# A change to a kernel

A Trainium2 kernel in Tile. Each change is traced through the code before it is run; then its result is given, and at the end why.

## The inputs

From the reference program:

~~~python
D_MODEL = 1024
BATCH = 1
SEQ = 256
DEPTH = 2
GRID_W = 64
HEAD_DIM = 64
POOL_WIDTH = D_MODEL // 4
POOL_WINDOWS = (2, 4, 8, 16)
POOL_GROUP = POOL_WIDTH // len(POOL_WINDOWS)
RWKV_WIDTH = D_MODEL // 4
RWKV_HEADS = RWKV_WIDTH // HEAD_DIM
DECAY_LORA = 32
AAA_LORA = 32
GATE_LORA = 64
GN_EPS = 64e-5
RWKV_IN = 3 * RWKV_WIDTH + 2 * DECAY_LORA + 2 * AAA_LORA + GATE_LORA
ATTN_WIDTH = D_MODEL // 2
ATTN_HEADS = ATTN_WIDTH // HEAD_DIM
ATTN_KV_HEADS = ATTN_HEADS // 4
ATTN_KV_WIDTH = ATTN_KV_HEADS * HEAD_DIM
Q_BLOCK = 128
ROPE_THETA = 10000.0
QK_EPS = 1e-6
IN_WIDTH = POOL_WIDTH + RWKV_IN + ATTN_WIDTH + 2 * ATTN_KV_WIDTH
N_GROUPS = 4
EXPERTS_PER_GROUP = 8
N_EXPERTS = N_GROUPS * EXPERTS_PER_GROUP
TOP_K = 2
EXPERT_HIDDEN = D_MODEL // 2
MOE_BLOCK = 256
DEEPNORM_ALPHA = float((2 * DEPTH) ** 0.25)
DEEPNORM_BETA = float((8 * DEPTH) ** -0.25)
LN_EPS = 1e-5
kernel_name = "hybrid_pool_rwkv7_axialgqa_hiermoe_encoder"
~~~

The reference program's inputs, by name, type and shape:

~~~text
x: float32 [1, 256, 1024]
w_in: float32 [2, 1024, 1984]
mu_prev: float32 [2, 960]
mu_next: float32 [2, 960]
pool_w: float32 [2, 4, 64, 64]
pool_scale: float32 [2, 256]
rw_w0: float32 [2, 2, 256]
rw_w_up: float32 [2, 2, 32, 256]
rw_a0: float32 [2, 2, 256]
rw_a_up: float32 [2, 2, 32, 256]
rw_g_up: float32 [2, 64, 256]
rw_k_k: float32 [2, 256]
rw_k_a: float32 [2, 256]
rw_r_k: float32 [2, 4, 64]
rw_gn_g: float32 [2, 256]
rw_gn_b: float32 [2, 256]
q_norm: float32 [2, 64]
k_norm: float32 [2, 64]
w_o: float32 [2, 1024, 1024]
ln1_g: float32 [2, 1024]
ln1_b: float32 [2, 1024]
router_group: float32 [2, 1024, 4]
router_group_b: float32 [2, 4]
router_expert: float32 [2, 1024, 32]
router_expert_b: float32 [2, 32]
exp_gate: float32 [2, 32, 1024, 512]
exp_up: float32 [2, 32, 1024, 512]
exp_down: float32 [2, 32, 512, 1024]
ln2_g: float32 [2, 1024]
ln2_b: float32 [2, 1024]
~~~

## The kernel

This version passes the check below. Parts that the changes do not touch are left out, as marked.

~~~python
import math
from contextlib import ExitStack
import concourse.bass as bass
import concourse.tile as tile
from concourse import mybir
from concourse._compat import with_exitstack
F32 = mybir.dt.float32
I32 = mybir.dt.int32
U32 = mybir.dt.uint32
AF = mybir.ActivationFunctionType
OP = mybir.AluOpType
AX = mybir.AxisListType
DEPTH = 2
T = 256
D = 1024
HD = 64
NE = 32
CH = 64
ALPHA = float((2 * DEPTH) ** 0.25)
KAPPA = math.exp(-0.5)
LN_EPS = 1e-5
GN_EPS = 64e-5
QK_EPS = 1e-6
NCP = 36
C_UP = NCP
C_GUP = C_UP + 512
C_PW = C_GUP + 256
C_RT = C_PW + 128
C_BR = C_RT + 320
C_LN = C_BR + 40 + 256
C_TOT = C_LN + 32
K_ID, K_BLK, K_TRI, K_AM = 0, 128, 256, 384
K_LN = K_AM + 256
K_L16 = K_LN + 32
K_I32 = K_L16 + 128
K_BM = K_I32 + 32
K_IOTA = K_BM + 2
K_COS = K_IOTA + 64
K_SIN = K_COS + 128
K_RC = K_SIN + 128
K_TOT = K_RC + 512
PLAN = [1, 0, 1, 1, 3, 0, 1, 2, 0, 0, 1, 1, 1, 2, 1, 0, 1, 1, 0, 0, 1, 2, 2, 0, 1, 2, 0, 2, 0, 0, 0, 0, 4, 0, 1, 2, 3, 1, 0, 1, 1, 0, 0, 4, 0, 0, 1, 0, 0, 2, 0, 1, 1, 1, 1, 1, 2, 0, 2, 3]
CUT = 0
RING = 4
RING2 = 3
SETS_SIG = "sigmoid_and_others"
SETS_EXP = "natural_log_exp_and_others"
SETS_SILU = "silu_and_others"
@with_exitstack
def tile_encoder(ctx: ExitStack, tc: tile.TileContext, x_tok, x_t, w_a0, w_a1, w_b0, w_b1, w_o,
                 cols, ln_rows, consts, e_gate, e_up, e_down, out):
    nc = tc.nc
    V, A, G, PE = nc.vector, nc.scalar, nc.gpsimd, nc.tensor
    PSUM = bass.MemoryType.PSUM
    cp = ctx.enter_context(tc.tile_pool(name="const", bufs=1))
    wp = ctx.enter_context(tc.tile_pool(name="ring", bufs=RING))
    xp = ctx.enter_context(tc.tile_pool(name="x", bufs=2))
    ctx.enter_context(tc.manual_schedule())
    def x8(name):
        return xp.tile([128, 2, D], F32, name=name, tag="x8", bufs=2)
    def x8t(name):
        return xp.tile([128, 8, T], F32, name=name, tag="x8", bufs=2)
    def ring(src, n=4096):
        w = wp.tile([128, 4096], F32, name="w", tag="w", bufs=RING)
        nc.sync.dma_start(out=w[:, :n], in_=src)
        return w[:, :n]
    def load_cols(l, eng=None):
        t_ = cp.tile([128, C_TOT], F32, name="ly", tag="ly", bufs=1)
        (eng or nc.sync).dma_start(out=t_, in_=cols[l])
        return t_
# ... lines 71 to 73 left out
    P = load_cols(0, nc.scalar)
    kc = cp.tile([128, K_TOT], F32, name="kc")
    wa1 = ring(w_a1[0])
    nc.scalar.dma_start(out=kc, in_=consts)
    x = x8("x")
    ident = kc[:, K_ID:K_ID + 128]
    blk = kc[:, K_BLK:K_BLK + 128]
    tri = kc[:, K_TRI:K_TRI + 128]
    amask = [kc[:, K_AM + 128 * d:K_AM + 128 * d + 128] for d in range(2)]
    lmask = kc[:, K_LN:K_LN + 32]
    m16 = [kc[:, K_L16 + 64 * d:K_L16 + 64 * d + 64] for d in range(2)]
    eye32 = kc[:, K_I32:K_I32 + 32]
    bsel = kc[:, K_BM:K_BM + 2]
    iota = kc[:, K_IOTA:K_IOTA + 64]
    cosc = kc[:, K_COS:K_COS + 128].rearrange("p (i d) -> p i d", i=2)
    sinc = kc[:, K_SIN:K_SIN + 128].rearrange("p (i d) -> p i d", i=2)
    rcnt = kc[:, K_RC:K_RC + 512].rearrange("p (j t) -> p j t", j=2)
    A.preload_act_table_set(SETS_SIG)
    zero = cp.tile([128, 512], mybir.dt.bfloat16, name="zero")
    G.memset(zero, 0.0)
    eps = cp.tile([128, 6], F32, name="eps")
    for n, v in enumerate((LN_EPS, GN_EPS, QK_EPS, 16.0 * math.log(2.0), -0.5, 1.0)):
        G.memset(eps[:, n:n + 1], v)
    smask = cp.tile([128, 512], F32, name="smask")
    G.memset(smask, 1.0)
    G.memset(smask.rearrange("p (c t) -> p c t", t=64)[:, :, 0:1], 0.0)
    ones = cp.tile([128, 128], F32, name="ones")
    G.memset(ones, 1.0)
    TTf = []
    for d in range(2):
        t_ = cp.tile([128, 8, 64], F32, name=f"TTf{d}")
        G.memset(t_, 0.0)
        TTf.append(t_)
    eye64 = cp.tile([128, 64], F32, name="eye64")
    lnc = cp.tile([128, 376], F32, name="lnc")
    lnc = {"rt": lnc[:, 0:320].rearrange("p (k e) -> p k e", k=8), "br": lnc[:, 320:360],
           "g2": lnc[:, 360:368], "b2": lnc[:, 368:376]}
    def clear(ps):
        PE.matmul(ps, lhsT=zero[:, 0:128], rhs=zero, start=True, stop=False, skip_group_check=True)
    def acc(ps, lhsT, rhs):
        PE.matmul(ps, lhsT=lhsT, rhs=rhs, start=False, stop=True, skip_group_check=True)
    def mm(ps, lhsT, rhs, start=True, stop=True, pos=None):
        if pos is None:
            PE.matmul(ps, lhsT=lhsT, rhs=rhs, start=start, stop=stop)
        else:
            PE.matmul(ps, lhsT=lhsT, rhs=rhs, start=start, stop=stop, tile_position=pos)
    def rsqrt_act(dst, src, bias, scale=1.0):
        A.activation(dst, src, AF.Ln, bias=bias, scale=scale)
        A.activation(dst, dst, AF.Exp, scale=-0.5)
    def half(h2):
        return slice(64 * h2, 64 * h2 + 64)
    def quad(q4):
        return slice(32 * q4, 32 * q4 + 32)
    def ln_core(pool, v, i):
        st = pool.tile([128, 2, 6], F32, name="lnst", tag="lnst", bufs=2)
        for h in range(2):
            V.bn_stats(st[:, h], v[:, i, 512 * h:512 * h + 512])
        mv = pool.tile([128, 5], F32, name="lnmv", tag="lnmv", bufs=2)
        V.bn_aggr(mv[:, 0:2], st)
        V.tensor_scalar(mv[:, 2:3], mv[:, 1:2], LN_EPS, None, op0=OP.add)
        G.tensor_tensor(mv[:, 3:4], mv[:, 2:3], eps[:, 4:5], op=OP.pow)
        V.scalar_tensor_tensor(mv[:, 4:5], mv[:, 0:1], -1.0, mv[:, 3:4], op0=OP.mult, op1=OP.mult)
        A.activation(v[:, i, 512:], v[:, i, 512:], AF.Identity, scale=mv[:, 3:4], bias=mv[:, 4:5])
        V.tensor_scalar(v[:, i, 0:512], v[:, i, 0:512], mv[:, 0:1], mv[:, 3:4], op0=OP.subtract, op1=OP.mult)
    def mixer(mix, pr, P, lnc, x, xT, wA0, wA1, wB0, wB1, wo):
        def s2(shape, name):
            return mix.tile(shape, F32, name=name, tag="r", bufs=16)
        def s4(shape, name):
            return mix.tile(shape, F32, name=name, tag="s4", bufs=6)
        def s1(shape, name):
            return mix.tile(shape, F32, name=name, tag="s1", bufs=6)
        def c2(shape, name):
            return mix.tile(shape, F32, name=name, tag="c2", bufs=6)
        def tiny(shape, name, bufs=1):
            return mix.tile(shape, F32, name=name, tag=name, bufs=bufs)
        def bank(name):
            return pr.tile([128, 512], F32, name=name, tag="r", bufs=5)
        def bankc(name):
            return pr.tile([128, 512], F32, name=name, tag="c", bufs=3)
        def col(n, rows=128):
            return P[0:rows, n:n + 1]
        def proj(bk, w, off, rows=128):
            ps = bk("pj")[0:rows, 0:256]
            for k in range(8):
                mm(ps, w[:, k, off:off + rows], xT[:, k], start=(k == 0), stop=(k == 7))
            return ps
        c0 = tiny([128, 8], "c0")
        kac = tiny([128, 2], "kac")
        def shift(ps, dst, m, rows=128):
            A.activation(dst, ps, AF.Copy, scale=c0[0:rows, m:m + 1])
            V.scalar_tensor_tensor(dst[:, 1:], ps[:, :T - 1], col(m, rows), dst[:, 1:], op0=OP.mult, op1=OP.add)
            V.scalar_tensor_tensor(dst[:, :T - 1], ps[:, 1:], col(8 + m, rows), dst[:, :T - 1],
                                   op0=OP.mult, op1=OP.add)
        ypl = tiny([128, 2, T], "ypl")
        oT = tiny([128, 4, T], "oT")
        def side():
            PW = T + 16
            dts = []
            for j in range(2):
                u = tiny([128, PW], "pu")
                G.memset(u[:, 0:8], 0.0)
                G.memset(u[:, PW - 8:PW], 0.0)
                ps = bankc("pj")[:, 0:256]
                for k in range(8):
                    mm(ps, wB0[:, k, 128 * j:128 * j + 128], xT[:, k], start=(k == 0), stop=(k == 7))
                    if k == 3:
                        yield
                A.copy(u[:, 8:8 + T], ps)
                sa = tiny([128, PW], "psa")
                sbb = tiny([128, PW], "psb")
                G.tensor_tensor(sa[:, 1:PW], u[:, 0:PW - 1], u[:, 1:PW], op=OP.add)
                if j == 0:
                    G.tensor_tensor(sbb[64:128, 8:8 + T], sa[64:128, 7:7 + T], sa[64:128, 9:9 + T], op=OP.add)
                    G.tensor_copy(sbb[0:64, 8:8 + T], sa[0:64, 8:8 + T])
                else:
                    G.tensor_tensor(sbb[:, 2:PW - 1], sa[:, 1:PW - 2], sa[:, 3:PW], op=OP.add)
                    G.tensor_tensor(sa[:, 4:PW - 3], sbb[:, 2:PW - 5], sbb[:, 6:PW - 1], op=OP.add)
                    G.tensor_tensor(sbb[64:128, 8:8 + T], sa[64:128, 4:4 + T], sa[64:128, 12:12 + T], op=OP.add)
                    G.tensor_copy(sbb[0:64, 8:8 + T], sa[0:64, 8:8 + T])
                dt_ = tiny([128, T], "pd", 2)
                G.tensor_tensor(dt_, sbb[:, 8:8 + T], rcnt[:, j], op=OP.mult)
                G.tensor_tensor(dt_, dt_, u[:, 8:8 + T], op=OP.subtract)
                dts.append(dt_)
                yield
            qn_b = P[:, C_BR + 40:C_BR + 40 + 256].rearrange("p (a d) -> p a d", a=4)
            def trig(tab, n, name):
                t_ = tiny([128, 2, 64], name)
                G.tensor_tensor(t_, tab, qn_b[:, n:n + 1].to_broadcast([128, 2, 64]), op=OP.mult)
                return t_
            gck, gsk, gcq, gsq = trig(cosc, 2, "gck"), trig(sinc, 3, "gsk"), trig(cosc, 0, "gcq"), trig(sinc, 1, "gsq")
            def rope(ps, nh, gc, gs, i, name):
                p4 = ps.rearrange("p (h d) -> p h d", h=nh)
                o = c2([128, nh, 64], name)
                t2 = c2([128, nh, 64], name + "t")
                V.tensor_tensor(o, p4, gc[:, i:i + 1].to_broadcast([128, nh, 64]), op=OP.mult)
                for hf in range(2):
                    V.tensor_tensor(t2[:, :, 32 * hf:32 * hf + 32], p4[:, :, 32 - 32 * hf:64 - 32 * hf],
                                    gs[:, i:i + 1, 32 * hf:32 * hf + 32].to_broadcast([128, nh, 32]), op=OP.mult)
                G.tensor_tensor(o, o, t2, op=OP.add)
                return o
            def rms(ps, nh, name):
                sq_ = c2([128, nh, 64], name + "q")
                A.activation(sq_.rearrange("p h d -> p (h d)"), ps, AF.Square)
                ss = tiny([128, nh], name + "s", 2)
                V.tensor_reduce(ss, sq_, axis=AX.X, op=OP.add)
                rsqrt_act(ss, ss, eps[:, 2:3], scale=1.0 / HD)
                return ss
# ... lines 221 to 237 left out
            def q_tr(i):
                pt = bankc("pqt")
                for a in range(4):
                    PE.transpose(pt[:, 128 * a:128 * a + 128], qrs[i][:, 128 * a:128 * a + 128], ident)
                A.copy(qT[:, :, 128 * i:128 * i + 128], pt.rearrange("p (a t) -> p a t", a=4))
            for i in range(2):
# ... lines 244 to 250 left out
                rq.append(r_)
                qrs.append(rope(ps, 8, gcq, gsq, i, "qr").rearrange("p h d -> p (h d)"))
                yield
                if i == 0:
                    pkt = bankc("pkt")
                    for n in range(2):
                        PE.transpose(pkt[:, 128 * n:128 * n + 128], krs[n].rearrange("p h d -> p (h d)"), ident)
                    A.copy(kT, pkt[:, 0:256])
                    yield
            for j in range(2):
                ps = bankc("pl")
                for g in range(2):
                    mm(ps[half(g), 0:T], P[half(g), C_PW + 64 * j:C_PW + 64 * j + 64], dts[j][half(g)])
                A.activation(ypl[:, j], ps[:, 0:T], AF.Copy, scale=col(34 + j))
            yield
            q_tr(0)
            yield
            q_tr(1)
            yield
            rt = P[:, C_RT:C_RT + 320].rearrange("p (k e) -> p k e", k=8)
            rtb = c2([128, 8, 40], "rtb")
            def lcol(m):
                return P[:, C_LN + 8 * m:C_LN + 8 * m + 8].rearrange("p (k e) -> p k e", e=1).to_broadcast([128, 8, 40])
            G.tensor_tensor(lnc["rt"], rt, lcol(0), op=OP.mult)
            G.tensor_tensor(rtb, rt, lcol(1), op=OP.mult)
# ... lines 276 to 296 left out
            def norm_t(pr_, sm):
                V.reciprocal(sm, sm)
                for i in range(2):
                    V.tensor_scalar(pr_[:, i], pr_[:, i], sm[:, i:i + 1], None, op0=OP.mult)
                pt = bankc("ptp").rearrange("p (s t) -> p s t", s=2)
                for s in range(2):
                    for i in range(2):
                        PE.transpose(pt[:, s, 128 * i:128 * i + 128], pr_[:, i, 128 * s:128 * s + 128], ident)
                pT = c2([128, 2, T], "pT")
                A.copy(pT, pt)
                return pT
            def pv(a, pts):
                po = bankc("po")
                for s in range(2):
                    for u in range(2):
                        mm(po[half(u), 0:T], Va[:, s, 64 * u:64 * u + 64], pts[u][:, s], start=(s == 0), stop=(s == 1))
                A.copy(oT[:, a], po[:, 0:T])
            yT = [ypl[:, 0], ypl[:, 1]] + [oT[:, a] for a in range(4)]
            sc, pts = [], []
            au = [(a, u) for a in range(4) for u in range(2)]
            for n in range(len(au) + 2):
                if n < len(au):
                    sc.append(scores(*au[n]))
                    yield
# ... lines 321 to 329 left out
            for i in range(2):
                for h in range(2):
                    ps = bankc("wo")
                    for k in range(6):
                        mm(ps, yT[k][:, 128 * i:128 * i + 128], wo[h][:, k], start=(k == 0), stop=(k == 5))
                        if k in (1, 3):
                            yield
                    o_ = x[:, i, 512 * h:512 * h + 512]
                    V.scalar_tensor_tensor(o_, o_, ALPHA, ps, op0=OP.mult, op1=OP.add)
                    yield
        gen = side()
        plan = iter(PLAN)
        def fill(n=None):
            for _ in range(next(plan, 0) if n is None else n):
                next(gen, None)
        V.tensor_scalar(c0, P[:, 0:8], -1.0, 1.0, op0=OP.mult, op1=OP.add)
        V.tensor_sub(c0, c0, P[:, 8:16])
        V.tensor_scalar(kac, P[:, 26:28], -1.0, 1.0, op0=OP.mult, op1=OP.add)
        wdad = s1([128, T], "wdad")
        shift(proj(bank, wA0, 0), wdad, 0)
        gd = s1([64, T], "gd")
        shift(proj(bank, wA0, 128, 64), gd, 1, 64)
        tw = s1([128, T], "tw")
        A.activation(tw[0:64], wdad[0:64], AF.Tanh)
        A.copy(tw[64:128], wdad[64:128])
        sgd = s1([64, T], "sgd")
        A.activation(sgd, gd, AF.Sigmoid)
        kf = s2([128, 2, T], "kf")
# ... lines 358 to 375 left out
        for j in range(2):
            mm(psg[:, j], P[0:64, C_GUP + 128 * j:C_GUP + 128 * j + 128], sgd)
        sq = s2([128, 512], "sq")
        kkf = kk.rearrange("p j t -> p (j t)")
        A.activation(sq, kkf, AF.Square)
        rf = s2([128, 2, T], "rf")
        vf = s2([128, 2, T], "vf")
        pr_ = [proj(bank, wA1, 128 * j) for j in range(2)]
        gg = s2([128, 2, T], "gg_s")
        A.copy(gg, psg)
        pss = bank("pss")
        mm(pss, blk, sq)
        A.preload_act_table_set(SETS_EXP)
        fill()
        rn = s2([128, 512], "rn")
        ss_ = s2([128, 512], "ss")
        pin, pex, pinv, pall = [], [], [], []
        for d in range(2):
            L = sga[d].rearrange("p j t -> p (j t)")
            if d == 0:
                V.tensor_tensor_scan(L, smask, L, 0.0, op0=OP.mult, op1=OP.add)
                V.tensor_scalar(ss_, pss, 1e-24, None, op0=OP.max)
            else:
                V.tensor_tensor_scan(L[:, ::-1], smask, L[:, ::-1], 0.0, op0=OP.mult, op1=OP.add)
            L3 = L.rearrange("p (c t) -> p c t", t=64)
            Pp = mix.tile([128, 8, 65], F32, name="Pp", tag="Pp", bufs=2)
            o = 1 - d
            G.memset(Pp[:, :, 64 * d:64 * d + 1], 1.0)
            A.activation(Pp[:, :, o:o + 64], L3, AF.Exp, scale=-KAPPA)
            Pi = s2([128, 2, T], "Pi")
            A.activation(Pi.rearrange("p j t -> p (j t)"), L, AF.Exp, scale=KAPPA)
# ... lines 407 to 410 left out
            pa = tiny([128, 8], f"pall{d}")
            G.tensor_copy(pa, Pp[:, :, 64 * (1 - d)])
            pall.append(pa.rearrange("p (j c) -> p j c", j=2))
            pin.append(Pp[:, :, o:o + 64])
            pex.append(Pp[:, :, d:d + 64])
            pinv.append(Pi)
        for j in range(2):
            shift(pr_[j], rf[:, j], 4 + j)
        V.scalar_tensor_tensor(sq, sq, -0.5, ss_, op0=OP.mult, op1=OP.mult)
        V.scalar_tensor_tensor(rn, sq, 1.5, rn, op0=OP.add, op1=OP.mult)
# ... lines 421 to 423 left out
        ZR = [s4([128, 2, 2, T], "zr") for d in range(2)]
        Bt, Kt, khl = [], [], []
        for d in range(2):
            a = sga[2 + d]
            kh = s2([128, 2, T], "kh")
            for j in range(2):
                V.tensor_scalar(kh[:, j], a[:, j], col(26 + j), kac[:, j:j + 1], op0=OP.mult, op1=OP.add)
            V.tensor_tensor(ZR[d][:, 0].rearrange(ch4, t=64), kk.rearrange(ch4, t=64), pex[d], op=OP.mult)
            V.tensor_mul(a, kk, a)
            V.tensor_mul(a, a, pinv[d])
            Bt.append(a)
            G.tensor_tensor(ZR[d][:, 1].rearrange(ch4, t=64), rf.rearrange(ch4, t=64), pin[d], op=OP.mult)
            khl.append(kh)
        for d in range(2):
            G.tensor_tensor(khl[d], khl[d], kf, op=OP.mult)
            kt = s2([128, 2, T], "kt")
            G.tensor_tensor(kt, khl[d], pinv[d], op=OP.mult)
            Kt.append(kt)
        pv_ = [proj(bank, wA1, 256 + 128 * j) for j in range(2)]
        for j in range(2):
            shift(pv_[j], vf[:, j], 6 + j)
        fill()
        khs = khl[0]
        G.tensor_tensor(khs, khs, khl[1], op=OP.add)
        G.tensor_tensor(khs, khs, rf, op=OP.mult)
        for j in range(2):
            G.tensor_scalar(khs[:, j], khs[:, j], col(28 + j), None, op0=OP.mult)
        bon = s2([128, 512], "bon")
        def q_of(q):
            return q // 4, (q // 2) % 2, q % 2
        xc = s2([128, 2, 2, 4, 32], "xc")
        lm = lmask.rearrange("p (q t) -> p q t", q=1).to_broadcast([128, 4, 32])
        for d in range(2):
            for hh in range(2):
                ps = bank("lp")[:, 0:128].rearrange("p (q t) -> p q t", q=4)
                for q in range(4):
                    jh, i = q // 2, q % 2
                    for qd in range(4):
                        t0 = 128 * i + 32 * qd
                        z = ZR[d][half(hh), 0, jh, t0:t0 + 32]
                        b = Bt[d][half(hh), jh, t0:t0 + 32]
                        mm(ps[quad(qd), q], z if d == 0 else b, b if d == 0 else z, pos=(64 * hh, 32 * qd))
                V.tensor_tensor(xc[:, d, hh], ps, lm, op=OP.mult)
                fill()
        lo = s2([128, 16, 2, 16], "lo")
        V.transpose(lo.rearrange("p s b r -> p s (b r)"),
                    xc.rearrange("p d h q (b s) -> p s b (d h q)", b=2))
        Tl, nMp = tiny([128, 272], "Tl"), tiny([128, 272], "nMp")
        def rc(t_):
            return t_[:, 0:256].rearrange("p (r c) -> p c r", c=16)
        V.tensor_tensor(rc(nMp), lo[:, :, 0], lo[:, :, 1], op=OP.add)
        V.tensor_tensor(rc(Tl), lo[:, :, 0], lo[:, :, 1], op=OP.add)
        V.memset(Tl.rearrange("p (a b) -> p a b", b=17)[:, :, 0:1], 1.0)
        def blkv(t_, m, lo_r, lo_c):
            n = 8 // m
            v_ = t_.rearrange("p (n e) -> p n e", n=n)[:, :, 16 * lo_r:16 * (lo_r + m)]
            return v_.rearrange("p n (r c) -> p n r c", c=16)[:, :, :, lo_c:lo_c + m]
        def lane_steps():
            for m in (2, 4, 8):
                n = 8 // m
                X = tiny([128, 64], "lx")[:, 0:n * m * m].rearrange("p (n i j) -> p n i j", n=n, i=m)
# ... lines 485 to 502 left out
        def chunk_prod(src, d, hh, at):
            ps = bank("ap").rearrange("p (q t) -> p q t", q=4)
            for q in range(4):
                jh, i = q // 2, q % 2
                for par in range(2):
                    t0 = 128 * i + 64 * par
                    mm(ps[half(par), q].rearrange("p (a t) -> p a t", a=2), src[half(hh), jh, t0:t0 + 64],
                       ZR[d][half(hh), :, jh, t0:t0 + 64])
            V.tensor_tensor(at[:, hh].rearrange("p q a t -> p q (a t)"), ps, mb[d], op=OP.mult)
        def to_tok(view, name):
            ps = bank("tk").rearrange("p (i n) -> p i n", i=2)
            for j in range(2):
                for i in range(2):
                    PE.transpose(ps[:, i, 128 * j:128 * j + 128], view(j, i), ident)
            o = s2([128, 2, 256], name)
            A.copy(o, ps)
            return o
        fill()
        for d in range(2):
            at = s4([128, 2, 4, 2, 64], "ATb")
            for hh in range(2):
                next(lanes, None)
                chunk_prod(Bt[d], d, hh, at)
                fill()
            ATb[d] = at.rearrange("p h q a t -> p (h q) a t")
        Vn = to_tok(lambda j, i: vf[:, j, 128 * i:128 * i + 128], "Vn")
        fill()
        psb = bank("psb")
        mm(psb, blk, khs.rearrange("p j t -> p (j t)"))
        next(lanes, None)
        Zn, Bn, Kn = [], [], []
        for d in range(2):
            Zn.append(to_tok(lambda j, i: ZR[d][:, 0, j, 128 * i:128 * i + 128], "Zn"))
            fill()
            Bn.append(to_tok(lambda j, i: Bt[d][:, j, 128 * i:128 * i + 128], "Bn"))
            fill()
        next(lanes, None)
        Tp = s2([128, 16, 2, 16], "Tp")
        for b in range(2):
            V.tensor_scalar(Tp[:, :, b], rc(Tl), bsel[:, b:b + 1], None, op0=OP.mult)
        TA = s2([128, 16, 2, 16], "TA")
        TB = s2([128, 16, 2, 16], "TB")
        V.transpose(TA.rearrange("p q b c -> p c b q"), Tp.rearrange("p c b r -> p c (b r)"))
        V.transpose(TB.rearrange("p q b c -> p c b q"), Tp.rearrange("p c b r -> p r b c"))
        TA = TA.rearrange("p q b c -> p q (b c)")
        TB = TB.rearrange("p q b c -> p q (b c)")
        TNc = [TA[:, 0:8], TB[:, 8:16]]
        TTc = [TB[:, 0:8], TA[:, 8:16]]
        V.tensor_mul(bon, psb, vf.rearrange("p j t -> p (j t)"))
        def nat(tile_, q, par):
            hh, jh, i = q_of(q)
            return tile_[half(par), i, 128 * jh + 64 * hh:128 * jh + 64 * hh + 64]
        def bank8(name):
            return bank(name).rearrange("p (q t) -> p q t", q=8)
        def b8(ap, n=64):
            return ap.rearrange("p (q t) -> p q t", q=1).to_broadcast([128, 8, n])
        AT16 = []
        for d in range(2):
            t_ = s2([128, 8, 64], "AT16")
            G.tensor_tensor(t_, ATb[d][:, :, 0], b8(m16[d]), op=OP.mult)
            AT16.append(t_)
        for d in range(2):
            at = s4([128, 2, 4, 2, 64], "ATk")
            for hh in range(2):
                chunk_prod(Kt[d], d, hh, at)
                fill()
            ATk[d] = at.rearrange("p h q a t -> p (h q) a t")
            Kn.append(to_tok(lambda j, i: Kt[d][:, j, 128 * i:128 * i + 128], "Kn"))
            fill()
        def bank32(name):
            return bank(name)[:, 0:256].rearrange("p (q t) -> p q t", q=8)
        def each32(ps, lhs, rhs):
            for q in range(8):
                for qd in range(4):
                    mm(ps[quad(qd), q], lhs(q, qd), rhs(q, qd), pos=(32 * qd, 32 * qd))
        Xk, IX, TN, X1 = [], [], [], []
        for d in range(2):
            ps = bank32("i1")
            each32(ps, lambda q, qd: AT16[d][quad(qd), q, 32 * (qd % 2):32 * (qd % 2) + 32],
                   lambda q, qd: TNc[d][quad(qd), q])
            t_ = s1([128, 8, 32], "IX")
            V.tensor_tensor(t_, b8(eye32, 32), ps, op=OP.subtract)
            IX.append(t_)
            fill()
        for d in range(2):
            psn = bank32("i2")
            each32(psn, lambda q, qd: TTc[d][quad(qd), q], lambda q, qd: IX[d][quad(qd), q])
            t_ = s1([128, 8, 32], "TN")
            V.tensor_copy(t_, psn)
            TN.append(t_)
            fill()
        for d in range(2):
            pst = bank32("i3")
# ... lines 596 to 612 left out
        for d in range(2):
            ps = bank8("xk")
            for q in range(8):
                for par in range(2):
                    mm(ps[half(par), q], ATk[d][half(par), q, 0], nat(Vn, q, par))
            xk = s2([128, 8, 64], "Xk")
            A.copy(xk, ps)
            Xk.append(xk)
            fill()
        for d in range(2):
            ps = bank32("i5")
            for q in range(8):
                for par in range(2):
                    sq_, tq_ = 2 * par + d, 2 * par + 1 - d
                    mm(ps[quad(sq_), q], X1[d][quad(tq_), q], TTf[d][quad(tq_), q, 32 * (1 - d):32 * (1 - d) + 32],
                       pos=(32 * tq_, 32 * sq_))
            for par in range(2):
                sq_ = 2 * par + d
                A.activation(TTf[d][quad(sq_), :, 32 * (1 - d):32 * (1 - d) + 32], ps[quad(sq_)], AF.Copy, scale=-1.0)
            fill()
        Gn, W2, HT, St = [], [], [], []
        for d in range(2):
            ps = bank8("gn")
            for q in range(8):
                for par in range(2):
                    mm(ps[half(par), q], TTf[d][half(par), q], nat(Zn[d], q, par))
            gn = s2([128, 8, 64], "Gn")
            A.copy(gn, ps)
            Gn.append(gn)
            fill()
        for d in range(2):
            ps = bank8("w2")
            for q in range(8):
                for par in range(2):
                    mm(ps[half(par), q], TTf[d][half(par), q], Xk[d][half(par), q])
            w2 = s2([128, 8, 64], "W2")
            A.activation(w2, ps, AF.Copy, scale=-1.0)
            W2.append(w2)
            fill()
        order = [[0, 1, 2, 3], [3, 2, 1, 0]]
        IN, PJ = [], []
        for d in range(2):
            HT.append(s2([128, 2, 4, 64], "HT"))
            IN.append(s1([128, 2, 2, 64], "IN"))
            PJ.append(s2([128, 2, 4, 64], "PJ"))
        for d in range(2):
            for par in range(2):
                nn = 1 if par else 2
                cs = [2 * i + par for i in range(2) if 2 * i + par != order[d][0]]
                p1 = bank("nh").rearrange("p (j c t) -> p j c t", j=2, t=64)
                for c in cs:
                    for jh in range(2):
                        for hh in range(2):
                            q = 4 * hh + 2 * jh + c // 2
                            mm(p1[half(hh), jh, c // 2], Gn[d][half(par), q], ATb[d][half(par), q, 1])
                            if c == nn:
                                mm(p1[half(hh), jh, 2], Gn[d][half(par), q], nat(Bn[d], q, par))
                for c in cs:
                    V.tensor_tensor(HT[d][:, :, c], ZR[d][:, 1, :, 64 * c:64 * c + 64], p1[:, :, c // 2],
                                    op=OP.subtract)
                V.tensor_tensor(IN[d][:, :, par],
                                eye64.rearrange("p (j t) -> p j t", j=1).to_broadcast([128, 2, 64]),
                                p1[:, :, 2], op=OP.subtract)
                fill()
        for d in range(2):
            for par in range(2):
# ... lines 679 to 681 left out
                for c in js:
                    for jh in range(2):
                        for hh in range(2):
                            q = 4 * hh + 2 * jh + c // 2
                            acc(p2[half(hh), jh, c // 2], nat(Kn[d], q, par), nat(Vn, q, par))
                            acc(p2[half(hh), jh, c // 2], nat(Bn[d], q, par), W2[d][half(par), q])
                for c in js:
# ... lines 689 to 692 left out
        def chain(s):
            for d in range(2):
                c = order[d][s]
                ps = bank("st").rearrange("p (j t) -> p j t", t=64)
                for jh in range(2):
                    for hh in range(2):
                        mm(ps[half(hh), jh], IN[d][half(hh), jh, c % 2], St[d][c][half(hh), jh])
                sn = tiny([128, 2, 64], "Sn", 4)
                for jh in range(2):
                    V.scalar_tensor_tensor(sn[:, jh], ps[:, jh], pall[d][:, jh, c:c + 1], PJ[d][:, jh, c],
                                           op0=OP.mult, op1=OP.add)
                St[d][order[d][s + 1]] = sn
        wkv = s2([128, 2, 4, 64], "wkv")
        def local_out(par):
            p1 = bank("ya").rearrange("p (j i t) -> p j i t", j=2, t=64)
            clear(p1.rearrange("p j c t -> p (j c t)"))
            for d in range(2):
                for jh in range(2):
                    for i in range(2):
                        for hh in range(2):
                            q = 4 * hh + 2 * jh + i
                            acc(p1[half(hh), jh, i], nat(Vn, q, par), ATk[d][half(par), q, 1])
                            acc(p1[half(hh), jh, i], W2[d][half(par), q], ATb[d][half(par), q, 1])
            A.copy(wkv.rearrange("p j (i r) t -> p j i r t", r=2)[:, :, :, par], p1[:, :, 0:2])
# ... lines 717 to 762 left out
    def experts(mo, pm, l, lnc, xh):
        def s2(shape, name, bufs=1):
            return mo.tile(shape, F32, name=name, tag=name, bufs=bufs)
        def tiny(shape, name, dt=F32, bufs=1):
            return mo.tile(shape, dt, name=name, tag=name, bufs=bufs)
        def bank(name, tag="a"):
            return pm.tile([128, 512], F32, name=name, tag=tag, bufs=2)
        nload = [0]
        def load(src):
            n = nload[0] % (RING + RING2)
            nload[0] += 1
            if RING - 2 <= n < RING - 2 + RING2:
                w = mo.tile([128, 4096], F32, name="w2", tag="w2", bufs=RING2)
                nc.sync.dma_start(out=w, in_=src)
                return w
            return ring(src)
        NPAIR = NE // 2
        def load_pair(p):
            g = [load(e_gate[l, 2 * p + a]).rearrange("p (k n) -> p k n", k=8) for a in range(2)]
            u = [load(e_up[l, 2 * p + a]).rearrange("p (k n) -> p k n", k=8) for a in range(2)]
            dn = [load(e_down[l, 2 * p + a]).rearrange("p (k n) -> p k n", k=4) for a in range(2)]
            return g, u, dn
        def load_ln(n):
            gb = []
            for m in range(2):
                b = s2([128, D], "lnb", 2)
                nc.sync.dma_start(out=b[0:1], in_=ln_rows[l, n + m:n + m + 1, :])
                gb.append(b)
            return gb
        def spread_ln(gb):
            for b in gb:
                G.partition_broadcast(b, b[0:1])
# ... lines 795 to 797 left out
        slot = tiny([128, 2, NE], "slot")
# ... lines 799 to 891 left out
            def bc(ap):
                return ap.rearrange("p i (a s) -> p i a s", s=1).to_broadcast([128, 2, 2, 64])
# ... lines 894 to 910 left out
        def gate_up(xg, wg, wu):
            ps_g, ps_u = bank("pg", "gu"), bank("pu", "gu")
            for ps, w in ((ps_g, wg), (ps_u, wu)):
                for k in range(8):
                    wk_ = [w(a, k) for a in range(2)]
                    for a in range(2):
                        mm(ps[half(a)], xg[:, k, 64 * a:64 * a + 64], wk_[a], start=(k == 0), stop=(k == 7))
            h_ = s2([128, 512], "h")
            A.activation(h_, ps_g, AF.Silu)
            V.tensor_mul(h_, h_, ps_u)
            return h_
# ... lines 922 to 937 left out
        def combine(oht, y):
            for i in range(2):
                for hf in range(2):
                    ps = bank("pc", "c")
                    mm(ps, oht[:, 128 * i:128 * i + 128], y[:, 512 * hf:512 * hf + 512])
                    o_ = xr[:, i, 512 * hf:512 * hf + 512]
                    V.tensor_add(o_, o_, ps)
        def pair_sl(p):
            return slot[:, :, 2 * p:2 * p + 2], gate[:, :, 2 * p:2 * p + 2]
# ... lines 947 to 957 left out
                        def wt(src, a, lo, ncol=512):
                            t_ = s2([128, D], "lnb", 2)[:, 0:ncol]
                            v_ = src[l].rearrange("(q a) p n -> a q p n", a=2)[a]
                            v_ = v_[bass.ds(pi, 1)].rearrange("o p n -> (o p) n")
                            nc.sync.dma_start(out=t_, in_=v_[:, lo:lo + ncol])
                            return t_
# ... lines 964 to 1036 left out
    def mixer_weights(l, a0, a1):
        w = [a0, a1, ring(w_b0[l]), ring(w_b1[l])]
        w = [t_.rearrange("p (k n) -> p k n", k=8) for t_ in w]
        return w + [[ring(w_o[l, h]).rearrange("p (k n) -> p k n", k=8) for h in range(2)]]
# ... lines 1041 to 1044 left out
    for l in range(DEPTH):
        with tc.tile_pool(name=f"mix{l}", bufs=1) as mix, tc.tile_pool(name=f"pr{l}", bufs=1, space=PSUM) as pr:
# ... lines 1047 to 1049 left out
        with tc.tile_pool(name=f"moe{l}", bufs=1) as mo, tc.tile_pool(name=f"pm{l}", bufs=1, space=PSUM) as pm:
# ... lines 1051 to 1055 left out
def _consts():
    import numpy as np
    f = np.float32
    k = np.zeros((128, K_TOT), f)
    p = np.arange(128)
    s = p % 64
    k[:, K_ID:K_ID + 128] = np.eye(128)
    k[:, K_BLK:K_BLK + 128] = (p[:, None] // 64) == (p[None] // 64)
    k[:, K_TRI:K_TRI + 128] = p[:, None] < p[None]
    t = np.arange(64)
    for d in range(2):
        gt = (t[None] > s[:, None]) if d == 0 else (t[None] < s[:, None])
        ge = (t[None] >= s[:, None]) if d == 0 else (t[None] <= s[:, None])
        k[:, K_AM + 128 * d:K_AM + 128 * d + 64] = gt
        k[:, K_AM + 128 * d + 64:K_AM + 128 * d + 128] = ge
        same = (s[:, None] // 32) == (t[None] // 32)
        hs, ht = (s[:, None] // 16) % 2, (t[None] // 16) % 2
        k[:, K_L16 + 64 * d:K_L16 + 64 * d + 64] = same & (hs == d) & (ht == 1 - d)
    a, b = (p % 32)[:, None], np.arange(32)[None]
    k[:, K_LN:K_LN + 32] = -((a > b) & (a // 16 == b // 16)).astype(f)
    k[:, K_I32:K_I32 + 32] = a == b
    k[:, K_BM] = (p // 16) % 2 == 0
    k[:, K_BM + 1] = (p // 16) % 2 == 1
    k[:, K_IOTA:K_IOTA + 64] = np.arange(1, 65)
    tok = np.arange(T)
    half = HD // 2
    inv = (f(10000.0) ** (-np.arange(0, half, 2, dtype=f) / f(half))).astype(f)
    ar = (tok // 64).astype(f)[:, None] * inv
    ac = (tok % 64).astype(f)[:, None] * inv
    ang = np.concatenate([ar, ac, ar, ac], -1).astype(f)
    cos, sin = np.cos(ang).astype(f), np.sin(ang).astype(f)
    sin[:, 0:32] *= -1
    k[:, K_COS:K_COS + 128] = cos.reshape(2, 128, 64).transpose(1, 0, 2).reshape(128, 128)
    k[:, K_SIN:K_SIN + 128] = sin.reshape(2, 128, 64).transpose(1, 0, 2).reshape(128, 128)
    rc = np.zeros((256, T), f)
    for g, w in enumerate((2, 4, 8, 16)):
        lo, hi = np.clip(tok - w // 2, 0, T), np.clip(tok + w - w // 2, 0, T)
        rc[64 * g:64 * g + 64] = f(1.0) / (hi - lo).astype(f)
    k[:, K_RC:K_RC + 512] = rc.reshape(2, 128, T).transpose(1, 0, 2).reshape(128, 512)
    return k
def _layout(inp):
    import numpy as np
    f = np.float32
    g = {n: np.asarray(v) for n, v in inp.items()}
    L = DEPTH
    hp = np.r_[0:16, 32:48, 16:32, 48:64]
# ... lines 1102 to 1106 left out
    at = 256 + 960
# ... lines 1108 to 1110 left out
    def win(c):
        return np.ascontiguousarray(g["w_in"][:, :, c].reshape(L, 128, 8 * len(c)))
# ... lines 1113 to 1128 left out
    def two(o, a):
        c[:, :, o:o + 2] = a.reshape(L, 2, 128).transpose(0, 2, 1)
# ... lines 1131 to 1142 left out
    c[:, 0:64, C_GUP:C_GUP + 256] = g["rw_g_up"]
    c[:, :, C_PW:C_PW + 128] = g["pool_w"].reshape(L, 2, 128, 64).transpose(0, 2, 1, 3).reshape(L, 128, 128)
    rt = np.concatenate([g["router_group"], np.zeros((L, D, 4), f), g["router_expert"]], -1)
    c[:, :, C_RT:C_RT + 320] = rt.reshape(L, 128, 320)
    br = np.concatenate([g["router_group_b"], np.full((L, 4), -1e30, f), g["router_expert_b"], g["q_norm"][:, hp],
                         g["q_norm"][:, hr], g["k_norm"][:, hp], g["k_norm"][:, hr]], -1)
    c[:, :, C_BR:C_BR + 296] = br[:, None]
    for m, name in enumerate(("ln1_g", "ln1_b", "ln2_g", "ln2_b")):
        c[:, :, C_LN + 8 * m:C_LN + 8 * m + 8] = g[name].reshape(L, 128, 8)
    d["cols"] = c
    d["ln_rows"] = np.ascontiguousarray(np.stack([g["ln1_g"], g["ln1_b"], g["ln2_g"], g["ln2_b"]], 1))
    d["consts"] = _consts()
    d["e_gate"] = g["exp_gate"].reshape(L, NE, 128, 4096)
    d["e_up"] = g["exp_up"].reshape(L, NE, 128, 4096)
    d["e_down"] = g["exp_down"].reshape(L, NE, 128, 4096)
    return d
def kernel(**inputs):
    import numpy as np
    import concourse.bacc as _bacc
    from concourse.bass_utils import run_bass_kernel_spmd as _run
    nc = _bacc.Bacc("TRN2", target_bir_lowering=False, num_devices=1)
    arrays, args = {}, []
    for name, a in _layout(inputs).items():
        arrays[f"in_{name}_dram"] = a
        args.append(nc.dram_tensor(f"in_{name}_dram", a.shape, F32, kind="ExternalInput").ap())
    o = nc.dram_tensor("out_0_dram", (1, T, D), F32, kind="ExternalOutput").ap()
# ... lines 1169 to 1174 left out
~~~

## The check

Each version is built for the chip and then run in the instruction-level simulator with its race detector on. The run must end, and the outputs must be finite and agree with the reference within bounds. A version can fail by a data race, a semaphore race, a deadlock, NaN or inf, wrong values, a read of memory that it has not written, or a refusal by the build. The simulator fills memory that was never written with NaN and refuses most reads of bytes that still belong to an earlier tile. Tile gives a tile its slot at its first write; tiles of one tag take their slots in the order in which the code first writes them, while other ready work may be reordered; a deadlock over slots is found when the kernel is built.

## Change 1, to the kernel above

~~~diff
--- before.py
+++ after.py
@@ -37,18 +37,17 @@
 K_IOTA = K_BM + 2
 K_COS = K_IOTA + 64
 K_SIN = K_COS + 128
-K_RC = K_SIN + 128
-K_TOT = K_RC + 512
+K_TOT = K_SIN + 128
 PLAN = [1, 0, 1, 1, 3, 0, 1, 2, 0, 0, 1, 1, 1, 2, 1, 0, 1, 1, 0, 0, 1, 2, 2, 0, 1, 2, 0, 2, 0, 0, 0, 0, 4, 0, 1, 2, 3, 1, 0, 1, 1, 0, 0, 4, 0, 0, 1, 0, 0, 2, 0, 1, 1, 1, 1, 1, 2, 0, 2, 3]
 CUT = 0
-RING = 4
+RING = 5
 RING2 = 3
 SETS_SIG = "sigmoid_and_others"
 SETS_EXP = "natural_log_exp_and_others"
 SETS_SILU = "silu_and_others"
 @with_exitstack
 def tile_encoder(ctx: ExitStack, tc: tile.TileContext, x_tok, x_t, w_a0, w_a1, w_b0, w_b1, w_o,
-                 cols, ln_rows, consts, e_gate, e_up, e_down, out):
+                 cols, ln_rows, consts, rcnt, e_gate, e_up, e_down, out):
     nc = tc.nc
     V, A, G, PE = nc.vector, nc.scalar, nc.gpsimd, nc.tensor
     PSUM = bass.MemoryType.PSUM
@@ -87,23 +86,14 @@
     iota = kc[:, K_IOTA:K_IOTA + 64]
     cosc = kc[:, K_COS:K_COS + 128].rearrange("p (i d) -> p i d", i=2)
     sinc = kc[:, K_SIN:K_SIN + 128].rearrange("p (i d) -> p i d", i=2)
-    rcnt = kc[:, K_RC:K_RC + 512].rearrange("p (j t) -> p j t", j=2)
     A.preload_act_table_set(SETS_SIG)
     zero = cp.tile([128, 512], mybir.dt.bfloat16, name="zero")
     G.memset(zero, 0.0)
     eps = cp.tile([128, 6], F32, name="eps")
     for n, v in enumerate((LN_EPS, GN_EPS, QK_EPS, 16.0 * math.log(2.0), -0.5, 1.0)):
         G.memset(eps[:, n:n + 1], v)
-    smask = cp.tile([128, 512], F32, name="smask")
-    G.memset(smask, 1.0)
-    G.memset(smask.rearrange("p (c t) -> p c t", t=64)[:, :, 0:1], 0.0)
     ones = cp.tile([128, 128], F32, name="ones")
     G.memset(ones, 1.0)
-    TTf = []
-    for d in range(2):
-        t_ = cp.tile([128, 8, 64], F32, name=f"TTf{d}")
-        G.memset(t_, 0.0)
-        TTf.append(t_)
     eye64 = cp.tile([128, 64], F32, name="eye64")
     lnc = cp.tile([128, 376], F32, name="lnc")
     lnc = {"rt": lnc[:, 0:320].rearrange("p (k e) -> p k e", k=8), "br": lnc[:, 320:360],
@@ -137,11 +127,11 @@
         V.tensor_scalar(v[:, i, 0:512], v[:, i, 0:512], mv[:, 0:1], mv[:, 3:4], op0=OP.subtract, op1=OP.mult)
     def mixer(mix, pr, P, lnc, x, xT, wA0, wA1, wB0, wB1, wo):
         def s2(shape, name):
-            return mix.tile(shape, F32, name=name, tag="r", bufs=16)
+            return mix.tile(shape, F32, name=name, tag="r", bufs=9)
         def s4(shape, name):
             return mix.tile(shape, F32, name=name, tag="s4", bufs=6)
         def s1(shape, name):
-            return mix.tile(shape, F32, name=name, tag="s1", bufs=6)
+            return mix.tile(shape, F32, name=name, tag="s1", bufs=3)
         def c2(shape, name):
             return mix.tile(shape, F32, name=name, tag="c2", bufs=6)
         def tiny(shape, name, bufs=1):
@@ -165,12 +155,12 @@
             V.scalar_tensor_tensor(dst[:, :T - 1], ps[:, 1:], col(8 + m, rows), dst[:, :T - 1],
                                    op0=OP.mult, op1=OP.add)
         ypl = tiny([128, 2, T], "ypl")
-        oT = tiny([128, 4, T], "oT")
         def side():
             PW = T + 16
-            dts = []
+            rcn = c2([128, 2, T], "rcn")
+            nc.scalar.dma_start(out=rcn, in_=rcnt)
             for j in range(2):
-                u = tiny([128, PW], "pu")
+                u = c2([128, PW], "pu")
                 G.memset(u[:, 0:8], 0.0)
                 G.memset(u[:, PW - 8:PW], 0.0)
                 ps = bankc("pj")[:, 0:256]
@@ -179,8 +169,8 @@
                     if k == 3:
                         yield
                 A.copy(u[:, 8:8 + T], ps)
-                sa = tiny([128, PW], "psa")
-                sbb = tiny([128, PW], "psb")
+                sa = c2([128, PW], "psa")
+                sbb = c2([128, PW], "psb")
                 G.tensor_tensor(sa[:, 1:PW], u[:, 0:PW - 1], u[:, 1:PW], op=OP.add)
                 if j == 0:
                     G.tensor_tensor(sbb[64:128, 8:8 + T], sa[64:128, 7:7 + T], sa[64:128, 9:9 + T], op=OP.add)
@@ -190,10 +180,9 @@
                     G.tensor_tensor(sa[:, 4:PW - 3], sbb[:, 2:PW - 5], sbb[:, 6:PW - 1], op=OP.add)
                     G.tensor_tensor(sbb[64:128, 8:8 + T], sa[64:128, 4:4 + T], sa[64:128, 12:12 + T], op=OP.add)
                     G.tensor_copy(sbb[0:64, 8:8 + T], sa[0:64, 8:8 + T])
-                dt_ = tiny([128, T], "pd", 2)
-                G.tensor_tensor(dt_, sbb[:, 8:8 + T], rcnt[:, j], op=OP.mult)
+                dt_ = ypl[:, j]
+                G.tensor_tensor(dt_, sbb[:, 8:8 + T], rcn[:, j], op=OP.mult)
                 G.tensor_tensor(dt_, dt_, u[:, 8:8 + T], op=OP.subtract)
-                dts.append(dt_)
                 yield
             qn_b = P[:, C_BR + 40:C_BR + 40 + 256].rearrange("p (a d) -> p a d", a=4)
             def trig(tab, n, name):
@@ -260,7 +249,7 @@
             for j in range(2):
                 ps = bankc("pl")
                 for g in range(2):
-                    mm(ps[half(g), 0:T], P[half(g), C_PW + 64 * j:C_PW + 64 * j + 64], dts[j][half(g)])
+                    mm(ps[half(g), 0:T], P[half(g), C_PW + 64 * j:C_PW + 64 * j + 64], ypl[half(g), j])
                 A.activation(ypl[:, j], ps[:, 0:T], AF.Copy, scale=col(34 + j))
             yield
             q_tr(0)
@@ -310,8 +299,8 @@
                 for s in range(2):
                     for u in range(2):
                         mm(po[half(u), 0:T], Va[:, s, 64 * u:64 * u + 64], pts[u][:, s], start=(s == 0), stop=(s == 1))
-                A.copy(oT[:, a], po[:, 0:T])
-            yT = [ypl[:, 0], ypl[:, 1]] + [oT[:, a] for a in range(4)]
+                A.copy(qT[:, a], po[:, 0:T])
+            yT = [ypl[:, 0], ypl[:, 1]] + [qT[:, a] for a in range(4)]
             sc, pts = [], []
             au = [(a, u) for a in range(4) for u in range(2)]
             for n in range(len(au) + 2):
@@ -342,6 +331,9 @@
         def fill(n=None):
             for _ in range(next(plan, 0) if n is None else n):
                 next(gen, None)
+        smask = s2([128, 512], "smask")
+        G.memset(smask, 1.0)
+        G.memset(smask.rearrange("p (c t) -> p c t", t=64)[:, :, 0:1], 0.0)
         V.tensor_scalar(c0, P[:, 0:8], -1.0, 1.0, op0=OP.mult, op1=OP.add)
         V.tensor_sub(c0, c0, P[:, 8:16])
         V.tensor_scalar(kac, P[:, 26:28], -1.0, 1.0, op0=OP.mult, op1=OP.add)
@@ -392,12 +384,12 @@
         pin, pex, pinv, pall = [], [], [], []
         for d in range(2):
             L = sga[d].rearrange("p j t -> p (j t)")
+            L3 = L.rearrange("p (c t) -> p c t", t=64)
             if d == 0:
                 V.tensor_tensor_scan(L, smask, L, 0.0, op0=OP.mult, op1=OP.add)
                 V.tensor_scalar(ss_, pss, 1e-24, None, op0=OP.max)
             else:
                 V.tensor_tensor_scan(L[:, ::-1], smask, L[:, ::-1], 0.0, op0=OP.mult, op1=OP.add)
-            L3 = L.rearrange("p (c t) -> p c t", t=64)
             Pp = mix.tile([128, 8, 65], F32, name="Pp", tag="Pp", bufs=2)
             o = 1 - d
             G.memset(Pp[:, :, 64 * d:64 * d + 1], 1.0)
@@ -576,6 +568,9 @@
                 for qd in range(4):
                     mm(ps[quad(qd), q], lhs(q, qd), rhs(q, qd), pos=(32 * qd, 32 * qd))
         Xk, IX, TN, X1 = [], [], [], []
+        late = x8("late").rearrange("p i (h q t) -> p i h q t", h=2, t=64)
+        TTf = [late[:, 0, d] for d in range(2)]
+        G.memset(late[:, 0], 0.0)
         for d in range(2):
             ps = bank32("i1")
             each32(ps, lambda q, qd: AT16[d][quad(qd), q, 32 * (qd % 2):32 * (qd % 2) + 32],
@@ -636,7 +631,7 @@
             for q in range(8):
                 for par in range(2):
                     mm(ps[half(par), q], TTf[d][half(par), q], nat(Zn[d], q, par))
-            gn = s2([128, 8, 64], "Gn")
+            gn = late[:, 1, d]
             A.copy(gn, ps)
             Gn.append(gn)
             fill()
@@ -1091,8 +1086,7 @@
     for g, w in enumerate((2, 4, 8, 16)):
         lo, hi = np.clip(tok - w // 2, 0, T), np.clip(tok + w - w // 2, 0, T)
         rc[64 * g:64 * g + 64] = f(1.0) / (hi - lo).astype(f)
-    k[:, K_RC:K_RC + 512] = rc.reshape(2, 128, T).transpose(1, 0, 2).reshape(128, 512)
-    return k
+    return k, np.ascontiguousarray(rc.reshape(2, 128, T).transpose(1, 0, 2))
 def _layout(inp):
     import numpy as np
     f = np.float32
@@ -1151,7 +1145,7 @@
         c[:, :, C_LN + 8 * m:C_LN + 8 * m + 8] = g[name].reshape(L, 128, 8)
     d["cols"] = c
     d["ln_rows"] = np.ascontiguousarray(np.stack([g["ln1_g"], g["ln1_b"], g["ln2_g"], g["ln2_b"]], 1))
-    d["consts"] = _consts()
+    d["consts"], d["rcnt"] = _consts()
     d["e_gate"] = g["exp_gate"].reshape(L, NE, 128, 4096)
     d["e_up"] = g["exp_up"].reshape(L, NE, 128, 4096)
     d["e_down"] = g["exp_down"].reshape(L, NE, 128, 4096)
~~~

### Trace

1. The hunks, in order.
- Constants: `K_RC` leaves `kc` (`K_TOT` shrinks by 512 columns); `RING` 4 to 5 (tag "w"); new DRAM argument `rcnt`.
- Const pool: the view `rcnt`, `smask` and `TTf0/1` are removed.
- `mixer`: tag "r" `bufs` 16 to 9; tag "s1" `bufs` 6 to 3.
- `oT` removed; `rcn` (tag "c2") loaded by DMA on the scalar queue; `u`, `sa`, `sbb` move to tag "c2".
- `dt_` becomes `ypl[:, j]`; the pool matmul reads `ypl[half(g), j]`.
- `pv` writes `qT[:, a]`; `yT` reads `qT`.
- `smask` becomes the first `s2` tile (tag "r").
- `L3` is defined earlier (a view only).
- `late = x8("late")` (tag "x8", 2 slots) holds `TTf` and `Gn`.
- `_consts` returns `rc` separately; `_layout` adds `d["rcnt"]`.

2. SBUF space per partition. Growth: one ring slot, 4096 × 4 = 16384 B. Const pool shrinks by 2048 (`kc`) + 2048 (`smask`) + 4096 (`TTf`) = 8192 B, so the permanent pools grow by 8192 B. The mixer pool loses 7 × 2048 ("r") + 3 × 1024 ("s1") + 4096 (`oT`) + about 3 × 1088 + 2048 (`pu`, `psa`, `psb`, `pd`), about 26 KiB, so the mixer phase shrinks. The expert phase grows by 8192 B, and its total cannot be formed because `route`, `gather`, `down` and `overflow` are partly left out. That point stays open.

3. Tag "s1" with 3 slots. The first writes come in this order: `wdad` (slot A), `gd` (B), `tw` (C), `sgd`. Does `sgd` find a slot? The readers of `wdad` are `A.activation(tw[0:64], wdad[0:64], AF.Tanh)` and `A.copy(tw[64:128], wdad[64:128])`, both printed before `A.activation(sgd, gd, AF.Sigmoid)`. So `sgd` takes slot A, provided lines 358 to 375, which are left out, do not read `wdad`. This trip closes.

4. Tag "s1", second group. The loop `for d in range(2)` writes `IX[0]` and `IX[1]` through `V.tensor_tensor(t_, b8(eye32, 32), ps, op=OP.subtract)`, which takes two slots. In the i2 loop, trip d=0, `each32(psn, ..., IX[0])` reads `IX[0]` and `V.tensor_copy(t_, psn)` writes `TN[0]` into the third slot. On trip d=1, `TN[1]` needs a slot, which `IX[0]` gives up only once its last read is done. The i3 loop and the allocation of `X1` sit in lines 596 to 612, left out, so the s1 count cannot be finished and no finding rests on it.

5. Tag "r" with 9 slots. How many tiles are live at once in the printed lines? The point examined is `Kt[1]`, written by `G.tensor_tensor(kt, khl[d], pinv[d], op=OP.mult)` on trip d=1. The printed `s2` tiles that are written at or before that line and read at or after it:
- `kf`: read by `G.tensor_tensor(khl[d], khl[d], kf, ...)` just before, so it can be free and is not counted.
- `rf`: written by `shift(pr_[j], rf[:, j], 4 + j)`, read later by `G.tensor_tensor(khs, khs, rf, op=OP.mult)`. Count 1.
- `gg`: written by `A.copy(gg, psg)`; its reader is not printed. Count uncertain.
- `khl[0]`, `khl[1]`: both read later by `G.tensor_tensor(khs, khs, khl[1], op=OP.add)`. Count 3.
- `pinv[1]`: an input of this instruction. Count 4.
- `Kt[0]`, `Kt[1]`: read much later in `chunk_prod(Kt[d], ...)`. Count 6.
Six are certain here, and the allocators of `sga` and `kk` are left out. This point alone does not exceed 9.

6. A later point: the write of `Kn[0]` by `A.copy(o, ps)` in `to_tok`, trip d=0 of the `ATk` loop. The `s2` tiles first written earlier in code order and read after this write:
- `Vn`: read by `nat(Vn, q, par)` in the "xk" loop and in `local_out`. 1.
- `Zn[0]`, `Zn[1]`: read by `nat(Zn[d], q, par)` in the "gn" loop. 3.
- `Bn[0]`, `Bn[1]`: read by `nat(Bn[d], q, par)` in "nh" and `acc(p2...)`. 5.
- `TA`, `TB`: read through `TNc[d]` in "i1" and `TTc[d]` in "i2". 7.
- `AT16[0]`, `AT16[1]`: read in "i1". 9.
- `Kt[0]`, `Kt[1]`: `Kt[0]` is transposed into PSUM before the copy and can be free; `Kt[1]` is read on trip d=1. 10.
- `bon`: written by `V.tensor_mul(bon, psb, ...)`; its reader is not printed, so it is left uncounted.

7. Step 6 counts by code position, but ready work may be reordered, so each holder is tested against what its release depends on. The readers of `AT16`, `TA` and `TB` do not need `Kn`, so the cycle is sought earlier, among tiles that every schedule has to hold together. Consider the write of `AT16[0]`, which comes after `Vn`, `Zn0`, `Bn0`, `Zn1`, `Bn1`, `Tp`, `TA`, `TB`, `bon` in first-write order.
- `Vn` has readers in `local_out`, which need `W2`, an "r" tile written later. Held.
- `Zn[0]`, `Zn[1]` are read with `TTf[d]`, which "i5" completes from `X1`, later than "i1" in the chain of the inversion. Held.
- `Bn[0]`, `Bn[1]` are read together with `W2[d]`, a later "r" tile. Held.
- `TA`, `TB`: `TNc[0] = TA[:, 0:8]` is read with `AT16[0]`, and `TNc[1] = TB[:, 8:16]` with `AT16[1]`. Held.
- `Kt[0]`, `Kt[1]`: the readers are `chunk_prod` into an s4 tile and transposes into a "tk" bank. They could be freed early only by running these ahead and holding PSUM banks of tag "r" until `Kn` is written.
That gives 7 held, plus `AT16[0]` and `AT16[1]` = 9, with no room for `bon`.

8. `bon` is written before `AT16[0]`, and no printed line through `local_out` reads it, including all the printed lines from its write to "i1". Its reader therefore comes after both `AT16` writes in code order. With `bon` at 8 and `AT16[0]` at 9, `AT16[1]` needs `AT16[0]` released by "i1" with d=0. That is possible, but it requires both `Kt` tiles and `gg` to be gone already. After it, `Kn[0]` and `Kn[1]` join `Vn`, `Bn0`, `Bn1`, all held until `acc(p2..., nat(Bn[d]...), W2[d]...)` and its neighbour. At the write of `W2[0]` the holders are `Vn`, `Bn0`, `Bn1`, `Kn0`, `Kn1`, `Xk[1]` (read only for `W2[1]`), `bon` and `W2[0]`, which makes 8; `Xk[0]` is read by the matmuls before that write and can be free. `HT[0]` then follows with `Vn`, `Bn`×2, `Kn`×2, `W2`×2 held, `Vn` and `W2` until `local_out`. The bound is tight at every point, and `gg`, which also has no printed reader before line 717, makes 10 at `AT16[0]` and 9 at `W2[0]`. The kernel also runs under `tc.manual_schedule()`. In code order on TensorE the `Kt` readers follow instructions that stand behind those writes, and the step 6 count of 10 plus `bon` and `gg` applies. A tenth tile waits for a slot whose release needs that tile.

9. Remaining places.
- Tag "c2": `rcn`, then three tiles for j=0, then `u` and `sa` for j=1 make 6. `sbb` for j=1 takes a slot freed by a j=0 tile; the last reader of these tiles is `G.tensor_tensor(dt_, dt_, u[...])`. This closes.
- `ypl[:, j]` is written by GpSimd, read by the matmul and overwritten from PSUM. These are tracked accesses on one tile.
- `late[:, 0]` is zeroed before use, and `late[:, 1, d]` is written by `A.copy(gn, ps)` before `Gn` is read. `late` needs the slot of `xT`, since `x` stays live, and the last `xT` readers in `side` are partly left out.
- `qT[:, a]` is overwritten after the scores of head group `a`; `scores` is left out.
- The `smask` pattern is unchanged.

10. Weighing. The cut of tag "r" from 16 to 9 leaves more tiles live together than there are slots, around `AT16`, `Kn` and `W2`. The forecast is a deadlock over slots found at build. The cut of "s1" to 3 may add a second cycle of the same kind. A refusal for space in the expert phase is only possible and ranks lower.

Verdict before the run: it deadlocks (chance of passing: 3 in 100).

### Result

The version deadlocked.

~~~text
DeadlockException: Deadlock detected!
Tile ss_241 (needed by I-243, InstTensorScalarPtr from kernel.py::390) is waiting for a slot of tag 'r' of pool 'mix0' (bufs=9); all of that tag's slots are held by gg_s_225, kf_148, kk_173, sga0_170, sga1_185, sga2_191, sga3_197, smask_111, sq_203.
Tile w_1697 (needed by I-1698, InstDMACopy from kernel.py::64) is waiting for a slot of tag 'w' (without tag= or offset=, a tile's tag is its name) of pool 'ring' (bufs=5); all of that tag's slots are held by w_100, w_1695, w_94, w_96, w_98.
If the tiles on a line above must be live at the same time, raise bufs= for their tag or give some of them another tag.
  line 1164, in kernel: with tile.TileContext(nc) as tc:
~~~

## Trying a fix

The first line of the message concerns tag 'r', `bufs=9`. Before `V.tensor_scalar(ss_, pss, 1e-24, ...)`, nine tiles are held: `smask`, `kf`, `kk`, four `sga`, `sq`, `gg`. `smask` is still needed by the d=1 scan, `sq` and `kk` after the loop, so `ss_` is a tenth tile. The cut to 9 sets this off, earlier than step 8 sought it. The 'w' line, with `w_1697`, is likely its consequence: weights whose readers stand behind the stall. Later needs are larger: `Kn[0]` meets `Vn`, two `Zn`, two `Bn`, `TA`, `TB`, two `AT16`, `Kt[1]`, `bon`, `gg`, thirteen with itself. In tag "s1", `IX` and `TN` are four tiles, and `IX` is likely read again in "i3". A repair must supply more slots or leave fewer tiles of the tag live together; removing `smask` alone would leave the later needs.

~~~diff
--- before.py
+++ after.py
@@ -128,9 +128,9 @@
     def mixer(mix, pr, P, lnc, x, xT, wA0, wA1, wB0, wB1, wo):
         def s2(shape, name):
-            return mix.tile(shape, F32, name=name, tag="r", bufs=9)
+            return mix.tile(shape, F32, name=name, tag="r", bufs=16)
         def s4(shape, name):
             return mix.tile(shape, F32, name=name, tag="s4", bufs=6)
         def s1(shape, name):
-            return mix.tile(shape, F32, name=name, tag="s1", bufs=3)
+            return mix.tile(shape, F32, name=name, tag="s1", bufs=6)
         def c2(shape, name):
             return mix.tile(shape, F32, name=name, tag="c2", bufs=6)
~~~

Sixteen slots cover the ten tiles at `ss_` and the later thirteen or so; `Gn` has left the tag. Six "s1" slots restore the old supply. Permanent pools grow 8192 bytes, while removing `oT`, `pu`, `psa`, `psb` and `pd` saves 4096 + 3264 + 2048 = 9408, so the mixer phase ends 1216 below the passing version. Open risks are the expert phase, 8192 bytes larger, and `late` waiting for `xT` readers in left-out lines. These risks weigh less than the closed deadlock. Chance of passing: 76 in 100.

The patched version passed the check.

The run confirms that 16 "r" slots and 6 "s1" slots build and give right values; it was not run on a chip. The patch cures the shortage for the check and gives up both cuts, 7 × 2048 + 3 × 1024 bytes of the mixer's saving, but keeps `RING = 5`. That `IX` is likely read again in "i3" was a guess at left-out lines. The thirteen at `Kn[0]` is a count by code position, and its `gg` and `bon` rest on left-out lines; without these two it is eleven, still above 9. That 16 is the least count is not shown.

## Why change 1 failed

The rule comes from Tile's allocation: a tile takes its slot at its first write, and tiles of one tag that must be live together cannot outnumber `bufs`. Before the change 16 slots were enough, and `smask` lived in the const pool, outside the tag. The change lowered the supply and added a holder at once.

On a chip. The build stops while the instructions are being ordered, so no program exists and nothing reaches a chip.

The trace in hindsight. The cut was right, the place wrong: steps 6 to 8 sought the shortage at `Kn[0]`, `AT16` and `W2`, but the build stops earlier, at `ss_`. Step 5 began counting after that point, and step 9 passed over the slot that `smask` now holds. Step 6 decided the forecast, and its count of 10 by code position holds; a deadlock there was not run. Step 8 rested on left-out lines for the readers of `gg` and `bon`. Its sentence that the bound is tight at every point is false: step 6 finds ten holders before `Kn[0]` itself, and the message shows nine at `ss_` before the tenth. The patched version restores "s1" to 6. It still uses `late` and the larger ring, and it passed, so neither the doubt of step 9 about `late` nor the space doubt of step 2 came true.

To carry over. When `bufs` of a shared tag is cut, or a tile is moved into that tag, count the tiles that must be live at each first write from the tag's first tile onward, including the newcomer. In that tag the build gets no further than the earliest write at which this count exceeds `bufs`.
